# A change to a kernel

A Trainium2 kernel in raw Bass. Each change is traced through the code before it is run; then its result is given, and at the end why.

## The inputs

From the reference program:

~~~python
D_MODEL = 1024
BATCH = 1
SEQ = 256
DEPTH = 1
HEAD_DIM = 64
RMS_EPS = 1e-6
NEG_INF = -1e30
ATTN_SCALE = HEAD_DIM ** -0.5
POOL_WIDTH = 512
POOL_GROUPS = 4
POOL_GROUP_DIM = POOL_WIDTH // POOL_GROUPS
POOL_WINDOWS = (2, 4, 8, 16)
SWA_Q_HEADS = 8
SWA_KV_HEADS = 2
SWA_GROUP = SWA_Q_HEADS // SWA_KV_HEADS
SWA_WINDOW = 128
SWA_BLOCK = 128
SWA_WIDTH = SWA_Q_HEADS * HEAD_DIM
SWA_KV_WIDTH = SWA_KV_HEADS * HEAD_DIM
MOBA_HEADS = 8
MOBA_BLOCK = 256
MOBA_TOPK = 3
MOBA_Q_CHUNK = 64
MOBA_WIDTH = MOBA_HEADS * HEAD_DIM
N_BRANCH = 3
IN_SIZES = (POOL_WIDTH, POOL_WIDTH,
            SWA_WIDTH, SWA_KV_WIDTH, SWA_KV_WIDTH, SWA_WIDTH,
            MOBA_WIDTH, MOBA_WIDTH, MOBA_WIDTH, MOBA_WIDTH,
            N_BRANCH * D_MODEL)
IN_WIDTH = sum(IN_SIZES)
DEPTH_2 = 2
CHUNK = 64
LEFT_CHUNKS = 8
BAND_CHUNKS = LEFT_CHUNKS + 1
BAND = BAND_CHUNKS * CHUNK
MIX_WIDTH = D_MODEL
RWKV_WIDTH = MIX_WIDTH // 2
ATT_WIDTH = MIX_WIDTH - RWKV_WIDTH
DECAY_LORA = 64
def setup_inputs(seed=0):
    out = dict(first_inputs(seed))
    for name, value in second_inputs(seed + 1).items():
        if name != "x":
            out[name + "_2"] = value
    return out
def setup_inputs(seed=0):
    import zlib
    import numpy as np
    out = dict(_drawn_inputs(seed))
    spreads = {}
    factors = {'sink_logits': 8.0,
     'l0_a0_2': 3.565,
     'l0_k_k_2': 4.249,
     'l0_lnx_b_2': 6.618,
     'l1_pw1_b_2': 6.966,
     'l1_dw_b_2': 3.564,
     'l1_ln_b_2': 7.48,
     'l1_pw2_b_2': 4.721}
    for name, (base, spread) in spreads.items():
        noise = np.random.default_rng([zlib.crc32(name.encode()), seed]).standard_normal(out[name].shape)
        drawn = base * np.exp(spread * noise) if base else spread * noise
        out[name] = __import__('jax').numpy.asarray(drawn.astype(out[name].dtype))
    for name, factor in factors.items():
        out[name] = (out[name] * factor).astype(out[name].dtype)
    return out
~~~

## The kernel

This version passes the check below. Parts that the changes do not touch are left out, as marked.

~~~python
from contextlib import ExitStack
import math
import numpy as np
import concourse.bass as bass
from concourse import mybir
F32 = mybir.dt.float32
F32R = mybir.dt.float32r
ALU = mybir.AluOpType
ACT = mybir.ActivationFunctionType
AX_X = mybir.AxisListType.X
P = 128
T = 256
NT = T // P
DM = 1024
KC = DM // P
HD = 64
NEG = -1e30
SCALE = HD ** -0.5
UNIT = 2048
RAWS, WBUFS = 4, 3
C = 32
NCH = T // C
DECAY = math.exp(-0.5)
TAPS = 31
PAD = TAPS - 1
SHIFTS = 4
TAP_GROUPS = 8
UCOLS = 288
POOL_WINDOWS = (2, 4, 8, 16)
FF_STEPS = 16
AX, AZ, BQ, BKV, BZ, CQ, CK, CV, CZ, GATES = 0, 512, 1024, 1536, 1792, 2304, 2816, 3328, 3840, 4352
Q2, K2, V2 = 1792, 2304, 2816
def shape_constants():
    names, parts, at = {}, [], 0
    def put(name, a):
        nonlocal at
        a = np.asarray(a, np.float32)
        names[name] = (at, at + a.shape[1])
        parts.append(a)
        at += a.shape[1]
# ... lines 41 to 64 left out
    put("scan_keep", np.tile((np.arange(T) % C != 0).astype(np.float32), (P, 4)))
    return names, keep, np.ascontiguousarray(np.concatenate(parts, 1))
CONST, NKEEP, CONSTS = shape_constants()
VECS = [("norm_g", 8), ("pool_scale", 4), ("l0_norm_mix_2", 8), ("l0_shift_mu_2", 14),
# ... lines 69 to 72 left out
VROW = {}
NVROWS = 0
# ... lines 75 to 77 left out
INVERSE = [("GN", "dve"), ("GA", "dve"), ("GD", "dve"), ("AV", "act"), ("N2", "act"), ("D2", "dve"),
# ... lines 79 to 81 left out
    def __init__(self):
        self.units, self.uses, self.count, self.done = [], {}, [0] * 8, {}
        self.turn = 0
    def use(self, name, bank=None):
        if bank is None:
            bank = self.turn
            self.turn ^= 1
        assert name not in self.uses
        self.uses[name] = (bank, self.count[bank])
        self.count[bank] += 1
        return name
    def unit(self, kind, w, row, col, last):
        self.units.append((kind, w, row, col))
        self.done[len(self.units) - 1] = last
def plan():
    s = Plan()
    def norm(tag):
        for q in range(4):
            s.use(f"{tag}_t{q}", q)
    def t_units(tag, w, col, n):
        for i in range(n):
            s.unit("T", w, 0, col + 256 * i, s.use(f"{tag}{i}"))
    def nat_units(tag, w, col, banks):
        s.unit("N", w, 0, col, None)
        for b, bank in enumerate(banks):
            s.use(f"{tag}{b}", bank)
        s.unit("N", w, 512, col, f"{tag}1")
    def proj_out(tag, w):
        for c in range(2):
            nat_units(f"{tag}{c}_", w, 512 * c, (4 + 2 * c, 5 + 2 * c))
    def heads(first, n):
        for a in range(first, first + n):
            s.use(f"sc{a}", 2 + a % 2)
            s.use(f"pt{a}", 4)
            if a % 2:
                s.use(f"o{a // 2}", 5)
# ... lines 118 to 174 left out
    def ffn(tag, up, down):
        norm(tag)
        for i in range(FF_STEPS + 1):
            if i < FF_STEPS:
                s.unit("T", up, 0, 256 * i, s.use(f"up{tag}_{i}"))
            if i >= 1:
                if i == FF_STEPS:
                    for b in range(4):
                        s.use(f"dn{tag}_{b}", 4 + b)
                s.unit("D", down, 256 * (i - 1), 0, f"dn{tag}_3" if i == FF_STEPS else None)
    ffn("f0", "l0_ffn_up_2", "l0_ffn_down_2")
    norm("n4")
    for i in range(4):
        s.unit("T", "l1_pw1_2", 0, 256 * i, s.use(f"pa{i}"))
        s.unit("T", "l1_pw1_2", 0, DM + 256 * i, s.use(f"pb{i}"))
        s.use(f"taps{i}", 4 + i)
    s.use("lnm"), s.use("lnv")
    proj_out("pw", "l1_pw2_2")
    ffn("f1", "l1_ffn_up_2", "l1_ffn_down_2")
    return s
RW_ORDER = (6, 2, 3, 0, 1, 4, 5)
PRODUCTS = [(name, g) for g in range(4) for name in ("A3", "A4")]
DOWN = {"f0": "l0_ffn_down_2", "f1": "l1_ffn_down_2"}
UP = {"f0": "l0_ffn_up_2", "f1": "l1_ffn_up_2"}
GAIN = {"n0": "norm_g", "n2": "l0_norm_mix_2", "f0": "l0_norm_ffn_2", "n4": "l1_norm_mix_2",
        "f1": "l1_norm_ffn_2"}
def build(nc, A, consts_d, ext_d, out_d):
    PL = plan()
    UNITS = PL.units
    NU = len(UNITS)
    UID = {u: n for n, u in enumerate(UNITS)}
    PARTIAL = [n for n in range(NU) if PL.done[n] is None]
    def mat(name):
        a = A[name]
        return a[0] if len(a.shape) == 3 else a
    def vec(name):
        a = A[name]
        return a[0] if len(a.shape) == 2 else a
    ctx = ExitStack()
    with ctx:
        def sb(name, shape, dt=F32):
            return ctx.enter_context(nc.sbuf_tensor(name, shape, dt))
        sems = {}
        def E(name):
            if name not in sems:
                sems[name] = ctx.enter_context(nc.semaphore(name))
            return sems[name]
# ... lines 222 to 224 left out
        with ExitStack() as y_ctx:
            yh = y_ctx.enter_context(nc.sbuf_tensor("yh", [P, 12, T], F32R))
            yl = y_ctx.enter_context(nc.sbuf_tensor("yl", [P, 12, T], F32R))
# ... lines 228 to 235 left out
        ytmp = sb("ytmp", [P, 2, 512])
        extra_t = sb("extra_t", [P, 2, 512])
        thb = sb("thb", [P, 2, 514])
        with ExitStack() as split_ctx:
            xh = split_ctx.enter_context(nc.sbuf_tensor("xh", [P, KC, T], F32R))
            xl = split_ctx.enter_context(nc.sbuf_tensor("xl", [P, KC, T], F32R))
        over = sb("over", [P, 2 * KC * T])
        NSLOT = 13
        arena = sb("arena", [P, NSLOT * 1024])
        banks = ctx.enter_context(nc.psum_tensor("banks", [P, 8, 512], F32))
        def const(name):
            a, b = CONST[name]
            return cst[:, a:b]
# ... lines 249 to 251 left out
        def slot(n, count=1):
            return arena[:, n * 1024:(n + count) * 1024]
        def oslot(n, count=1):
            return over[:, n * 1024:(n + count) * 1024]
        def chunks(ap):
            return ap.rearrange("p (c t) -> p c t", t=T)
        def tiles(ap):
            return ap.rearrange("p (s n) -> p s n", s=NT)
        def vcol(name, i=0):
            return vt[:, VROW[name] + i:VROW[name] + i + 1]
        MS = small[:, 0:2]
        SS = small[:, 116:120]
        RSTD, RSQ, MHALF, NMAX = small[:, 2:4], small[:, 4:6], small[:, 6:8], small[:, 8:24]
        DEN, ES = small[:, 24:40], small[:, 40:56]
        HSCALE, EPSG, EPSL = small[:, 72:76], small[:, 76:77], small[:, 77:78]
# ... lines 267 to 289 left out
        SSG = small[:, 122:126]
# ... lines 291 to 299 left out
        def spare(low, c):
            return yover[:, (12 * low + c) * T:(12 * low + c + 4) * T]
# ... lines 302 to 307 left out
        Z = oslot(0, 2).rearrange("p (w s h d) -> p w s h d", w=2, s=NT, h=8)
# ... lines 309 to 311 left out
        WT = chunks(slot(2))
        def products(g):
            return slot((7, 9, 8, 12)[g])
        def S(c):
            place = extra_t if c < 4 else over[:, 2048:3072].rearrange("p (i n) -> p i n", i=2)
            return place[:, (c % 4) // 2, (c % 2) * 256:(c % 2) * 256 + 256]
        SA = tiles(slot(4))
        YT = chunks(LD)
        acc = chunks(slot(0, 2))
        upad = arena[:, 2048:2048 + 8 * UCOLS].rearrange("p (c t) -> p c t", t=UCOLS)
        lnsq = chunks(slot(5, 2))
        lnsd = slot(7)[:, T:2 * T]
        pw2b = slot(10)
        def shifted(i):
            at = 5120 + (i % 2) * 8 * UCOLS
            return arena[:, at:at + 8 * UCOLS].rearrange("p (j q t) -> p j q t", j=2, q=4)
        def tap_blocks(i):
            return yover[:, (i % 2) * 2048:(i % 2) * 2048 + 2048].rearrange("p (g b m) -> p g b m", g=TAP_GROUPS, m=32)
        filled = [E(f"filled{b}") for b in range(8)]
        emptied = [E(f"emptied{b}") for b in range(8)]
        def bank(name):
            return banks[:, PL.uses[name][0], :]
        def wait_full(eng, name):
            b, n = PL.uses[name]
            eng.wait_ge(filled[b], n + 1)
        def wait_empty(eng, name):
            b, n = PL.uses[name]
            eng.wait_ge(emptied[b], n + 1)
        def full(name):
            return filled[PL.uses[name][0]]
        def empty(name):
            return emptied[PL.uses[name][0]]
        def wait_unit_used(eng, u):
            if PL.done[u] is None:
                eng.wait_ge(E("unit_summed"), PARTIAL.index(u) + 1)
            else:
                wait_full(eng, PL.done[u])
        def wait_pv(eng, a):
            if a % 2:
                wait_full(eng, f"o{a // 2}")
            else:
                eng.wait_ge(E("pv_even"), a // 2 + 1)
        def head_views(a):
            kind, h = divmod(a, 8)
            hp, pair = HD * (h % 2), h // 2
            q = (bq, cq, q2)[kind][hp:hp + HD, pair, :]
            if kind == 0:
                return q, bk[hp:hp + HD, pair // 2, :], bv[:, :, HD * (h // 4):HD * (h // 4) + HD]
            return q, (ck, k2)[kind - 1][hp:hp + HD, pair, :], (cv, v2)[kind - 1][:, :, HD * h:HD * h + HD]
        def exps_done(a):
            return 3 * min(a + 1, 8) + 2 * max(0, a - 7)
        def combo_cols(g):
            tt, par = divmod(g, 2)
            return [(tt, par + 2 * i) for i in range(4)]
# ... lines 366 to 375 left out
                    sp.wait_ge(E("lo_split"), n - RAWS + 1)
                sp.dma_start(raw[:, n % RAWS, :].rearrange("p (j n) -> p j n", n=cols),
                             mat(w)[r:r + rows, c:c + cols].rearrange("(j p) n -> p j n", p=P))\
                    .then_inc(E(f"unit_loaded{n % RAWS}"), 16)
            sp.wait_ge(E("out_ready"), 2)
            sp.dma_start(out_d[0].rearrange("(s p) n -> p s n", p=P), xn[:, :, :]).then_inc(E("out_stored"), 16)
            sp.wait_ge(E("out_stored"), 16)
        @block.gpsimd
        def _(pool):
            nc.gpsimd.memset(MHALF, -0.5).then_inc(E("pool_consts"), 1)
            nc.gpsimd.memset(EPSG, 64e-5).then_inc(E("pool_consts"), 1)
            nc.gpsimd.memset(EPSL, 1e-5).then_inc(E("pool_consts"), 1)
            pool.wait_ge(E("pool_consts"), 3)
            nc.gpsimd.memset(absent_tap, 0.0).then_inc(E("absent_tap_zeroed"), 1)
            pool.wait_ge(E("absent_tap_zeroed"), 1)
            means = [0]
            def rows_rstd():
                for t in range(NT):
                    means[0] += 1
                    pool.wait_ge(E("mean_square"), means[0])
                    nc.gpsimd.tensor_tensor(RSTD[:, t:t + 1], MS[:, t:t + 1], MHALF[:, 0:1], ALU.pow)\
                        .then_inc(E("rstd_ready"), 1)
            rows_rstd()
            for name, k in VECS[1:]:
                r = VROW[name]
                pool.dma_start(vrows[r:r + k, :], vec(name).rearrange("(k c) -> k c", c=P))\
                    .then_inc(E("vectors_loaded"), 16)
            for g in range(TAP_GROUPS):
                n = min(SHIFTS, TAPS - SHIFTS * g)
                pool.dma_start(dwrows[32 * (g % 4):32 * (g % 4) + 32, P * (g // 4):P * (g // 4) + 32 * n]
                               .rearrange("b (s m) -> b s m", s=n),
                               A["l1_dw_2"][SHIFTS * g:SHIFTS * g + n, :].rearrange("s (b m) -> b s m", m=32))\
                    .then_inc(E("vectors_loaded"), 16)
            pool.dma_start(poolw, A["pool_w"][0].rearrange("g c d -> c g d")).then_inc(E("poolw_loaded"), 16)
            pool.dma_start(sinkb, bass.AP(tensor=A["sink_logits"].tensor, offset=0, ap=[[0, P], [1, 8]]))\
                .then_inc(E("sinks_loaded"), 16)
            wait_full(pool, "n0_t2")
            wait_full(pool, "n0_t3")
            pool.dma_start(pool_m, consts_d[:, CONST["pool2"][0]:CONST["pool2"][0] + 1536])\
                .then_inc(E("pool_m_loaded"), 16)
            pool.wait_ge(E("merged_lo"), 8)
            pool.dma_start(gfin, bass.AP(tensor=A["final_norm_g"].tensor, offset=0, ap=[[0, P], [1, DM]]))\
                .then_inc(E("gain_loaded"), 16)
            pool.dma_start(unfold, consts_d[:, CONST["unfold0"][0]:CONST["unfold3"][1]]).then_inc(E("unfold_loaded"), 16)
            pool.dma_start(keep, consts_d[:, CONST["scan_keep"][0]:CONST["scan_keep"][1]]).then_inc(E("keep_loaded"), 16)
            pool.dma_start(extr[:, 0:257], A["l0_rel_bias_2"]).then_inc(E("rel_loaded"), 16)
            pool.wait_ge(E("rel_loaded"), 16)
            nc.gpsimd.tensor_copy(extr[:, 257:384], extr[:, 256:257].broadcast_to([8, 127])).then_inc(E("rel_extended"), 1)
            pool.wait_ge(E("rel_extended"), 1)
            pool.dma_start(ext_d, extr).then_inc(E("rel_stored"), 16)
            for i in range(2):
                for j in range(2):
                    nc.gpsimd.memset(thb[:, i, 257 * j:257 * j + 1], 0.0).then_inc(E("shift_zeroed"), 1)
            means[0] += 1
            pool.wait_ge(E("mean_square"), means[0])
            nc.gpsimd.tensor_tensor(R12, RSQ, MHALF, ALU.pow).then_inc(E("rstd_ready"), 1)
            nc.gpsimd.tensor_tensor(RSTD, MS, MHALF, ALU.pow).then_inc(E("rstd_ready"), 1)
            pool.wait_ge(E("gained"), 4)
            pool.wait_ge(E("rel_stored"), 16)
            pool.dma_start(band, bass.AP(tensor=ext_d.tensor, offset=1, ap=[[1, P], [384, 8], [1, T]]))\
                .then_inc(E("band_loaded"), 16)
            pool.wait_ge(E("band_loaded"), 16)
            nc.gpsimd.memset(band[0:64, :, 0:64], NEG).then_inc(E("band_ready"), 1)
            wait_full(pool, "n2_t2")
            wait_full(pool, "n2_t3")
            pool.dma_start(lora[0:64, 0, :], A["l0_w2_2"]).then_inc(E("lora_loaded"), 16)
            pool.dma_start(lora[64:128, 1, :], A["l0_a2_2"]).then_inc(E("lora_loaded"), 16)
            pool.dma_start(lora[:, 2, :], A["l0_g2_2"]).then_inc(E("lora_loaded"), 16)
            wait_empty(pool, "bo0")
            wait_empty(pool, "bo1")
            for c in range(4):
                nc.gpsimd.tensor_scalar(chunks(bonus)[:, c, :], chunks(bonus)[:, c, :], vcol("l0_lnx_b_2", c), None,
                                        ALU.add).then_inc(E("bonus_shifted"), 1)
            pool.wait_ge(E("bonus_shifted"), 4)
            wait_empty(pool, "gg0")
            wait_empty(pool, "gg1")
            nc.gpsimd.tensor_tensor(bonus, bonus, gT, ALU.mult).then_inc(E("bonus_gated"), 1)
            pool.wait_ge(E("bonus_gated"), 1)
            for c in range(4):
                nc.gpsimd.tensor_scalar(chunks(gT)[:, c, :], chunks(gT)[:, c, :], vcol("l0_lnx_w_2", c), None,
                                        ALU.mult).then_inc(E("gates_folded"), 1)
            rows_rstd()
            for c in range(8):
                nc.gpsimd.memset(upad[:, c, 0:PAD], 0.0).then_inc(E("pad_zeroed"), 1)
                nc.gpsimd.memset(upad[:, c, PAD + T:UCOLS], 0.0).then_inc(E("pad_zeroed"), 1)
            pool.dma_start(pw2b, bass.AP(tensor=A["l1_pw2_b_2"].tensor, offset=0, ap=[[0, P], [1, DM]]))\
                .then_inc(E("pw2b_loaded"), 16)
            pool.wait_ge(E("ln_lo"), 4)
            pool.dma_start(gfin, bass.AP(tensor=A["final_norm_2"].tensor, offset=0, ap=[[0, P], [1, DM]]))\
                .then_inc(E("gain_loaded"), 16)
            rows_rstd()
        @block.scalar
        def _(act):
            chain = [0]
            unit = [0]
            ysplit = [0]
            def mark(ins):
                chain[0] += 1
                ins.then_inc(E("act_steps"), 1)
            def sync():
                act.wait_ge(E("act_steps"), chain[0])
            def split(u):
                if u >= NU:
                    return
                act.wait_ge(E(f"unit_loaded{u % RAWS}"), 16 * (u // RAWS + 1))
                if u >= WBUFS:
                    wait_unit_used(act, u - WBUFS)
                nc.scalar.activation(wh[:, u % WBUFS, :], raw[:, u % RAWS, :], ACT.Copy).then_inc(E("hi_split"), 1)
            def next_unit():
                split(unit[0] + 2)
                unit[0] += 1
            def copy_out(dst, name, cols=512, scale=1.0):
                wait_full(act, name)
                src = bank(name)[:, 0:cols]
                if len(dst.shape) == 3:
                    src = src.rearrange("p (a b) -> p a b", a=dst.shape[1])
                nc.scalar.activation(dst, src, ACT.Copy, scale=scale).then_inc(empty(name), 1)
            def squares(residual=None, gain=False):
                order = [(0, 0), (0, 1), (1, 0), (1, 1)]
                if residual and not residual.startswith("dn"):
                    order = [(0, 0), (1, 0), (0, 1), (1, 1)]
                for t, c in order:
                    if residual:
                        wait_empty(act, f"{residual}_{2 * t + c}" if residual.startswith("dn") else f"{residual}{c}_{t}")
                    nc.scalar.activation(scratch[:, t * DM + c * 512:t * DM + c * 512 + 512],
                                         xn[:, t, 512 * c:512 * c + 512], ACT.Square, scale=DM ** -0.5,
                                         accum_out=SS[:, 2 * t + c:2 * t + c + 1]).then_inc(E("squares_summed"), 1)
                    if gain:
                        act.wait_ge(E("gained"), 2 * c + t + 1)
                        h = slice(t * DM + c * 512, t * DM + c * 512 + 512)
                        nc.scalar.activation(slot(6, 2)[:, h], gained[:, h], ACT.Square, scale=DM ** -0.5,
                                             accum_out=SSG[:, 2 * t + c:2 * t + c + 1]).then_inc(E("squares_summed"), 1)
            def split_norm(tag):
                for q in range(4):
                    wait_full(act, f"{tag}_t{q}")
                    for i in range(2):
                        k = 2 * q + i
                        nc.scalar.activation(xh[:, k, :], bank(f"{tag}_t{q}")[:, i * T:(i + 1) * T], ACT.Copy,
                                             scale=vcol(GAIN[tag], k)).then_inc(E("norm_hi"), 1)
            def silu_tanh(name, k):
                wait_full(act, name)
                if k >= 2:
                    wait_empty(act, f"{'abc'[k // 2 - 1]}z{k % 2}")
                nc.scalar.activation(thb[:, k % 2, 0:512], bank(name), ACT.Tanh, scale=0.5).then_inc(E("silu_tanh"), 1)
            def split_y(chunk, n, use):
                k = ysplit[0]
                ysplit[0] += 1
                wait_empty(act, use)
                nc.scalar.activation(yh[:, chunk:chunk + n, :], chunks(ytmp[:, k % 2, 0:n * T]), ACT.Copy)\
                    .then_inc(E("y_hi"), 1)
            def exps(a):
                act.wait_ge(E("neg_max"), a + 1)
                k = a % 8
                m = NMAX[:, 2 * k:2 * k + 2]
                for i, (lo, hi) in enumerate(((0, P), (P, 384))):
                    nc.scalar.activation(att[:, a % 2, lo:hi], att[:, a % 2, lo:hi], ACT.Exp, bias=m[:, i:i + 1],
                                         accum_out=DEN[:, 2 * k + i:2 * k + i + 1]).then_inc(E("exp_done"), 1)
                if a < 8:
                    nc.scalar.activation(ES[:, 2 * k:2 * k + 2], m, ACT.Exp, bias=sinkb[:, a:a + 1])\
                        .then_inc(E("exp_done"), 1)
            def heads_step(s, base, n, with_unit=True):
                if 1 <= s <= n:
                    a = base + s - 1
                    wait_full(act, f"pt{a}")
                    if a >= 2:
                        wait_pv(act, a - 2)
                    nc.scalar.activation(ptb[:, a % 2, :], bank(f"pt{a}")[:, 0:384], ACT.Copy).then_inc(emptied[4], 1)
                if with_unit:
                    next_unit()
                if s < n:
                    exps(base + s)
# ... lines 547 to 603 left out
            def step():
                s = next(heads, None)
                if s is None:
                    next_unit()
                else:
                    heads_step(s, 0, 16)
# ... lines 610 to 679 left out
                                ins = nc.scalar.activation(chunks(dst)[:, c, :], bank(f"{tag}{i}")[:, j * T:(j + 1) * T],
                                                           ACT.Tanh, scale=0.5, bias=bias[:, c:c + 1])
                                if j:
                                    ins.then_inc(empty(f"{tag}{i}"), 1)
                                else:
                                    mark(ins)
                    for i in range(2):
                        copy_out(gT[:, 512 * i:512 * i + 512], f"gg{i}")
                elif n == 2:
                    wait_empty(act, "rw2")
                    wait_empty(act, "rw3")
                    for c in range(4):
                        mark(nc.scalar.activation(chunks(kk)[:, c, :], kT[:, c, :], ACT.Copy, scale=vcol("l0_k_k_2", c)))
                    sync()
                    nc.scalar.activation(rk, kk, ACT.Square).then_inc(E("kk_squares"), 1)
                elif n == 3:
                    wait_full(act, "kn")
                    nc.scalar.activation(rk[:, 0:T], bank("kn")[:, 0:T], ACT.Sqrt).then_inc(empty("kn"), 1)
                elif n == 5:
                    act.wait_ge(E("prev_log"), 1)
                    nc.scalar.activation(Pc, Lc, ACT.Exp).then_inc(E("decay_exps"), 1)
                    nc.scalar.activation(Pinv, Lc, ACT.Exp, scale=-1.0).then_inc(E("decay_exps"), 1)
                    nc.scalar.activation(Pprev, Pprev, ACT.Exp).then_inc(E("decay_exps"), 1)
                    nc.scalar.activation(pcs[:, :], Lc[:, C - 1::C], ACT.Exp).then_inc(E("decay_exps"), 1)
            for n in range(7, 10):
                heads_step(n, 16, 8, with_unit=False)
            for name, dst in (("an", An), ("vn", Vn), ("kn", Kn), ("bn", Bn)):
                copy_out(dst[:, 0, :], f"nat_{name}0")
                copy_out(dst[:, 1, :], f"nat_{name}1")
            next_unit()
            for pair in range(2):
                for name, who in INVERSE:
                    for g in (2 * pair, 2 * pair + 1):
                        if who != "act":
                            continue
                        ts = tset[g % 2]
                        use = f"{name}_{g}"
                        if name == "AV":
                            wait_full(act, use)
                            tt, par = divmod(g, 2)
                            nc.scalar.activation(Z[:, 1, tt, par::2, :],
                                                 bank(use)[:, 0:256].rearrange("p (h d) -> p h d", h=4), ACT.Copy)\
                                .then_inc(empty(use), 1)
                        else:
                            copy_out(ts[{"N2": 5, "N4": 0, "D4": 1, "D8": 5, "Z1": 0, "EZ": 1}[name]], use)
            for i in range(2):
                copy_out(WT[:, :, i * P:(i + 1) * P], f"wt{i}")
            for i in range(2):
                copy_out(YT[:, :, i * P:(i + 1) * P], f"y{i}")
            for i in range(2):
                h = slice(512 * i, 512 * i + 512)
                wait_empty(act, f"gm{i}")
                nc.scalar.activation(slot(7)[:, h], slot(2)[:, h], ACT.Square).then_inc(E("gn_squares"), 1)
            wait_full(act, "gv")
            nc.scalar.activation(slot(9)[:, 0:T], bank("gv")[:, 0:T], ACT.Sqrt, scale=1.0 / HD, bias=EPSG)\
                .then_inc(empty("gv"), 1)
            next_unit()
            for i in range(2):
                act.wait_ge(E("rwkv_out"), i + 1)
                nc.scalar.activation(yh[:, 2 * i:2 * i + 2, :], chunks(slot(2))[:, 2 * i:2 * i + 2, :], ACT.Copy)\
                    .then_inc(E("rwkv_hi"), 1)
            for _ in range(2):
                next_unit()
            def ffn(tag, k0, residual):
                split_norm(tag)
                squares(residual)
                for i in range(FF_STEPS + 1):
                    if i < FF_STEPS:
                        next_unit()
                        k = k0 + i
                        name = f"up{tag}_{i}"
                        wait_full(act, name)
                        if k >= 2:
                            act.wait_ge(E("hidden_lo"), k - 1)
                        nc.scalar.activation(ytmp[:, k % 2, :], bank(name), ACT.Relu).then_inc(empty(name), 1)
                        wait_empty(act, name)
                        if i >= 3:
                            wait_unit_used(act, UID[("D", DOWN[tag], 256 * (i - 3), 0)])
                        nc.scalar.activation(yh[:, 2 * (i % 3):2 * (i % 3) + 2, :], chunks(ytmp[:, k % 2, :]),
                                             ACT.Square).then_inc(E("hidden_hi"), 1)
                    if i >= 1:
                        next_unit()
            ffn("f0", 0, "wp")
            squares("dnf0")
            split_norm("n4")
            def shift_rows(i):
                act.wait_ge(E("glu"), i + 1)
                if i >= 2:
                    wait_full(act, f"taps{i - 2}")
                for q in range(4):
                    for r in range(SHIFTS):
                        act.dma_start(shifted(i)[32 * r:32 * r + 32, :, q, 0:UCOLS - SHIFTS],
                                      upad[32 * q:32 * q + 32, 2 * i:2 * i + 2, r:r + UCOLS - SHIFTS])\
                            .then_inc(E(f"rows_shifted{i % 2}"), 16)
            def taps_out(i):
                wait_full(act, f"taps{i}")
                for j in range(2):
                    c = 2 * i + j
                    nc.scalar.activation(acc[:, c, :], bank(f"taps{i}")[:, j * T:(j + 1) * T], ACT.Identity, scale=0.5,
                                         bias=vcol("l1_dw_b_2", c)).then_inc(empty(f"taps{i}") if j else E("convolved"), 1)
            for i in range(4):
                next_unit()
                if i:
                    shift_rows(i - 1)
                for tag, dst, fn, scale, bias in (("pa", ytmp, ACT.Identity, 1.0, lambda c: vcol("l1_pw1_b_2", c)),
                                                  ("pb", thb, ACT.Tanh, 0.5, lambda c: hb[:, c:c + 1])):
                    if tag == "pb":
                        next_unit()
                    wait_full(act, f"{tag}{i}")
                    for j in range(2):
                        ins = nc.scalar.activation(dst[:, 0, j * T:(j + 1) * T], bank(f"{tag}{i}")[:, j * T:(j + 1) * T],
                                                   fn, scale=scale, bias=bias(2 * i + j))
                        if j:
                            ins.then_inc(empty(f"{tag}{i}"), 1)
                        else:
                            mark(ins)
                if i >= 2:
                    taps_out(i - 2)
            shift_rows(3)
            taps_out(2)
            taps_out(3)
            for k in range(4):
                if k == 3:
                    wait_empty(act, "lnm")
                else:
                    act.wait_ge(E("ln_centred"), k + 1)
                nc.scalar.activation(lnsq[:, 2 * k:2 * k + 2, :], acc[:, 2 * k:2 * k + 2, :], ACT.Square)\
                    .then_inc(E("ln_squares"), 1)
            wait_full(act, "lnv")
            nc.scalar.activation(lnsd, bank("lnv")[:, 0:T], ACT.Sqrt, scale=1.0 / DM, bias=EPSL).then_inc(empty("lnv"), 1)
            def ln_tanh(k):
                act.wait_ge(E("ln_divided"), k + 1)
                for c in (2 * k, 2 * k + 1):
                    nc.scalar.activation(lnsq[:, c, :], acc[:, c, :], ACT.Tanh, scale=hln[:, c:c + 1],
                                         bias=hln[:, 8 + c:9 + c]).then_inc(E("ln_tanh"), 1)
            def ln_hi(k):
                act.wait_ge(E("ln_silu"), k + 1)
                nc.scalar.activation(xh[:, 2 * k:2 * k + 2, :], lnsq[:, 2 * k:2 * k + 2, :], ACT.Copy, scale=0.5)\
                    .then_inc(E("ln_hi"), 1)
            ln_tanh(0), ln_tanh(1), ln_hi(0), ln_hi(1)
            ln_tanh(2), ln_tanh(3), ln_hi(2), ln_hi(3)
            for _ in range(4):
                next_unit()
            ffn("f1", FF_STEPS, "pw")
            squares("dnf1")
        @block.vector
        def _(dve):
            chain = [0]
            unit = [0]
            ysplit = [0]
            def mark(ins):
                chain[0] += 1
                ins.then_inc(E("dve_steps"), 1)
                return chain[0]
            def sync(n=None):
                dve.wait_ge(E("dve_steps"), n or chain[0])
            def split(u):
                if u >= NU:
                    return
                dve.wait_ge(E("hi_split"), u + 1)
                if u >= WBUFS:
                    wait_unit_used(dve, u - WBUFS)
                nc.vector.tensor_tensor(wl[:, u % WBUFS, :], raw[:, u % RAWS, :], wh[:, u % WBUFS, :].bitcast(F32),
                                        ALU.subtract).then_inc(E("lo_split"), 1)
            def next_unit():
                split(unit[0] + 2)
                unit[0] += 1
            summed, norms = [0], [0]
            xsplits = [0]
            def mean_squares(t):
                dve.wait_ge(E("squares_summed"), summed[0] + 2 * t + 2)
                return nc.vector.tensor_scalar(MS[:, t:t + 1], SS[:, 2 * t:2 * t + 1], SS[:, 2 * t + 1:2 * t + 2], 1e-6,
                                               ALU.add, ALU.add)
            def rstd_of(t):
                norms[0] += 1
                dve.wait_ge(E("rstd_ready"), norms[0])
                return RSTD[:, t:t + 1]
            def scale_rows(last=False):
                for t in range(NT):
                    mean_squares(t).then_inc(E("mean_square"), 1)
                for t in range(NT):
                    if last:
                        nc.vector.scalar_tensor_tensor(out=xn[:, t, :], in0=xn[:, t, :], scalar=rstd_of(t),
                                                       in1=gfin, op0=ALU.mult, op1=ALU.mult).then_inc(E("out_ready"), 1)
                    else:
                        nc.vector.tensor_scalar(scratch[:, t * DM:(t + 1) * DM], xn[:, t, :], rstd_of(t), None,
                                                ALU.mult).then_inc(E("rows_scaled"), 1)
                summed[0] += 4
            def squared_rstds():
                for t in range(NT):
                    mark(mean_squares(t))
                sync()
                mark(nc.vector.reciprocal(RSQ, MS))
                summed[0] += 4
            def split_norm(tag, qs=range(4)):
                for q in qs:
                    xsplits[0] += 2
                    dve.wait_ge(E("norm_hi"), xsplits[0])
                    for i in range(2):
                        k = 2 * q + i
                        ins = nc.vector.scalar_tensor_tensor(
                            out=xl[:, k, :], in0=bank(f"{tag}_t{q}")[:, i * T:(i + 1) * T], scalar=vcol(GAIN[tag], k),
                            in1=xh[:, k, :].bitcast(F32), op0=ALU.mult, op1=ALU.subtract)
                        if i:
                            ins.then_inc(empty(f"{tag}_t{q}"), 1)
                        else:
                            mark(ins)
            def silu(name, k):
                dve.wait_ge(E("silu_tanh"), k + 1)
                nc.vector.scalar_tensor_tensor(out=sz[k // 2][:, 2 * (k % 2):2 * (k % 2) + 2, :],
                                               in0=chunks(thb[:, k % 2, 0:512]), scalar=1.0, in1=chunks(bank(name)),
                                               op0=ALU.add, op1=ALU.mult).then_inc(empty(name), 1)
            def split_y(chunk, n):
                k = ysplit[0]
                ysplit[0] += 1
                dve.wait_ge(E("y_hi"), k + 1)
                nc.vector.tensor_tensor(yl[:, chunk:chunk + n, :], chunks(ytmp[:, k % 2, 0:n * T]),
                                        yh[:, chunk:chunk + n, :].bitcast(F32), ALU.subtract).then_inc(E("y_lo"), 1)
# ... lines 898 to 925 left out
            def probabilities(a):
                k = a % 8
                dve.wait_ge(E("exp_done"), exps_done(a))
                den = DEN[:, 2 * k:2 * k + 2]
                if a < 8:
                    mark(nc.vector.tensor_tensor(den, den, ES[:, 2 * k:2 * k + 2], ALU.add))
                    sync()
                mark(nc.vector.reciprocal(den, den))
                sync()
                for i, (lo, hi) in enumerate(((0, P), (P, 384))):
                    nc.vector.tensor_scalar(att[:, a % 2, lo:hi], att[:, a % 2, lo:hi], den[:, i:i + 1], None, ALU.mult)\
                        .then_inc(E("probs_ready"), 1)
# ... lines 938 to 955 left out
            def heads_after(s, base, n):
                if s < n:
                    probabilities(base + s)
# ... lines 959 to 983 left out
            def step():
                if head[0] < 18:
                    heads_step(head[0], 0, 16)
            def after():
                next_unit()
                heads_after(head[0], 0, 16)
                head[0] += 1
# ... lines 991 to 1147 left out
            def by_chunk(ap):
                return ap.rearrange("p (c t) -> p c t", t=C)
# ... lines 1150 to 1162 left out
            def four(ap):
                return ap.rearrange("p (h t) -> p h t", h=4)
            def masked(dst, use, mask, last=True):
                m = const(mask).rearrange("p (o t) -> p o t", o=1).broadcast_to([P, 4, P])
                ins = nc.vector.tensor_tensor(four(dst), four(bank(use)), m, ALU.mult)
                if last:
                    ins.then_inc(empty(use), 1)
                else:
                    mark(ins)
# ... lines 1172 to 1249 left out
            def halves_of(ap):
                return [ap[:, 0:512], ap[:, 512:1024]]
# ... lines 1252 to 1268 left out
            def ffn(tag, k0):
                for i in range(FF_STEPS + 1):
                    if i < FF_STEPS:
                        next_unit()
                        k = k0 + i
                        hid = ytmp[:, k % 2, :]
                        dve.wait_ge(E("hidden_hi"), k + 1)
                        mark(nc.vector.tensor_tensor(hid, hid, hid, ALU.mult))
                        sync()
                        nc.vector.tensor_tensor(yl[:, 2 * (i % 3):2 * (i % 3) + 2, :], chunks(hid),
                                                yh[:, 2 * (i % 3):2 * (i % 3) + 2, :].bitcast(F32), ALU.subtract)\
                            .then_inc(E("hidden_lo"), 1)
                        if i == 0:
                            squared_rstds()
                    if i >= 1:
                        next_unit()
                sync()
                for s in range(NT):
                    for c in range(2):
                        name = f"dn{tag}_{2 * s + c}"
                        wait_full(dve, name)
                        nc.vector.scalar_tensor_tensor(out=xn[:, s, 512 * c:512 * c + 512], in0=bank(name),
                                                       scalar=RSQ[:, s:s + 1], in1=xn[:, s, 512 * c:512 * c + 512],
                                                       op0=ALU.mult, op1=ALU.add).then_inc(empty(name), 1)
# ... lines 1293 to 1295 left out
            dve.wait_ge(E("pad_zeroed"), 16)
            def glu(i):
                wait_empty(dve, f"pa{i}")
                wait_empty(dve, f"pb{i}")
                nc.vector.scalar_tensor_tensor(out=upad[:, 2 * i:2 * i + 2, PAD:PAD + T], in0=chunks(thb[:, 0, 0:512]),
                                               scalar=1.0, in1=chunks(ytmp[:, 0, :]), op0=ALU.add, op1=ALU.mult)\
                    .then_inc(E("glu"), 1)
            def build_taps(i):
                if i >= 2:
                    wait_full(dve, f"taps{i - 2}")
                weights = dwt[:, :].rearrange("p (g b o) -> p g b o", g=TAP_GROUPS, o=1)[:, :, 8 * i:8 * i + 8, :]
                eye = const("eye32").rearrange("p (a b m) -> p a b m", a=1, b=1)
                nc.vector.tensor_tensor(tap_blocks(i), eye.broadcast_to([P, TAP_GROUPS, 8, 32]),
                                        weights.broadcast_to([P, TAP_GROUPS, 8, 32]), ALU.mult)\
                    .then_inc(E("taps_built"), 1)
            for i in range(4):
                next_unit()
                next_unit()
                build_taps(i)
                glu(i)
            wait_full(dve, "lnm")
            def on_pairs(col):
                return col.rearrange("p (o t) -> p o t", o=1).broadcast_to([P, 2, T])
# ... lines 1319 to 1328 left out
            def ln_divide(k):
                nc.vector.tensor_tensor(acc[:, 2 * k:2 * k + 2, :], acc[:, 2 * k:2 * k + 2, :], on_pairs(lnsd), ALU.mult)\
                    .then_inc(E("ln_divided"), 1)
            def ln_silu(k):
                dve.wait_ge(E("ln_tanh"), 2 * k + 2)
                for c in (2 * k, 2 * k + 1):
                    mark(nc.vector.tensor_scalar(acc[:, c, :], acc[:, c, :], vcol("l1_ln_w_2", c), vcol("l1_ln_b_2", c),
                                                 ALU.mult, ALU.add))
                sync()
                nc.vector.scalar_tensor_tensor(out=lnsq[:, 2 * k:2 * k + 2, :], in0=lnsq[:, 2 * k:2 * k + 2, :], scalar=1.0,
                                               in1=acc[:, 2 * k:2 * k + 2, :], op0=ALU.add, op1=ALU.mult)\
                    .then_inc(E("ln_silu"), 1)
            def ln_lo(k):
                dve.wait_ge(E("ln_hi"), k + 1)
                nc.vector.scalar_tensor_tensor(out=xl[:, 2 * k:2 * k + 2, :], in0=lnsq[:, 2 * k:2 * k + 2, :], scalar=0.5,
                                               in1=xh[:, 2 * k:2 * k + 2, :].bitcast(F32), op0=ALU.mult,
                                               op1=ALU.subtract).then_inc(E("ln_lo"), 1)
# ... lines 1346 to 1357 left out
        def _(pe):
# ... lines 1359 to 1361 left out
            def take(name):
                b, n = PL.uses[name]
                assert n == seen[b], name
                seen[b] += 1
                if n:
                    pe.wait_ge(emptied[b], n)
                return bank(name)
            def give(ins, name):
                ins.then_inc(full(name), 1)
            def wait_chunk(source, k):
                if source == "merged":
                    pe.wait_ge(E("merged_lo"), k + 1)
                elif source == "ln":
                    pe.wait_ge(E("ln_lo"), k // 2 + 1)
                elif source == "rwkv":
                    pe.wait_ge(E("rwkv_lo"), k // 2 + 1)
                elif source:
                    wait_empty(pe, f"{source}_t{k // 2}")
            def three(out, hh, hl, mh, ml, start, stop):
                mm(out, hh, mh, start=start, stop=False)
                mm(out, hh, ml, start=False, stop=False)
                return mm(out, hl, mh, start=False, stop=stop)
            def arrived(u):
                assert u == unit[0], (u, unit)
                unit[0] += 1
                pe.wait_ge(E("hi_split"), u + 1)
                pe.wait_ge(E("lo_split"), u + 1)
            def w_views(u, cols):
                return (wh[:, u % WBUFS, :].rearrange("p (j n) -> p j n", n=cols),
                        wl[:, u % WBUFS, :].rearrange("p (j n) -> p j n", n=cols))
# ... lines 1392 to 1439 left out
            def proj_out(tag, ah, al, source=None, norm=None):
                for c in range(2):
                    for half in range(2):
                        nat_unit((f"{tag}{c}_0", f"{tag}{c}_1"), half, ah, al, None if c else source)
                        if norm and c and not half:
                            row_transposes(norm, tag, 0)
                if norm:
                    row_transposes(norm, tag, 1)
            rows_scaled = [0]
            def norm_transposes(tag):
                for s in range(NT):
                    rows_scaled[0] += 1
                    pe.wait_ge(E("rows_scaled"), rows_scaled[0])
                    for q in range(4):
                        out = take(f"{tag}_t{q}") if s == 0 else bank(f"{tag}_t{q}")
                        for i in range(2):
                            k = 2 * q + i
                            ins = nc.tensor.transpose(out[:, i * T + s * P:i * T + s * P + P],
                                                      scratch[:, s * DM + k * P:s * DM + k * P + P], ident)
                        if s:
                            give(ins, f"{tag}_t{q}")
            def row_transposes(tag, residual, c):
                for q in (2 * c, 2 * c + 1):
                    out = take(f"{tag}_t{q}")
                    for s in range(NT):
                        wait_empty(pe, f"{residual}{c}_{s}")
                        for i in range(2):
                            k = 2 * q + i
                            ins = nc.tensor.transpose(out[:, i * T + s * P:i * T + s * P + P],
                                                      xn[:, s, k * P:k * P + P], ident)
                    give(ins, f"{tag}_t{q}")
# ... lines 1471 to 1539 left out
            def step():
                s = next(heads, None)
                if s is not None:
                    heads_step(s, 0, 16)
                if s == 7:
                    wait_empty(pe, "cq0"), wait_empty(pe, "cq1"), wait_empty(pe, "ck0"), wait_empty(pe, "ck1")
                if s == 9:
                    wait_empty(pe, "cv0"), wait_empty(pe, "cv1")
# ... lines 1548 to 1582 left out
            def head_rows(use, src):
                out = take(use)
                for p in range(4):
                    if use == "gv":
                        pe.wait_ge(E("gn_squares"), p // 2 + 1)
                    ins = mm(out[32 * p:32 * p + 32, 0:T], head_ones[:, 48:80], src[:, p * T:(p + 1) * T],
                             start=True, stop=True)
                give(ins, use)
            def unfold_rows(use, src):
                for i in range(2):
                    out = take(f"{use}{i}")
                    for j in range(2):
                        p = 2 * i + j
                        ins = mm(out[:, j * T:(j + 1) * T], unfold[:, p * P:(p + 1) * P], src[:, 0:T], start=True, stop=True)
                    give(ins, f"{use}{i}")
# ... lines 1598 to 1638 left out
            def htile(ap, tt, h):
                hp = HD * (h % 2)
                return ap[hp:hp + HD, (h // 2) * T + tt * P:(h // 2) * T + tt * P + P]
# ... lines 1642 to 1657 left out
                            def m(ap):
                                return ap[:, i * P:(i + 1) * P]
# ... lines 1660 to 1693 left out
                def both_parities(one):
                    for p in range(4):
                        last = [one(p, par) for par in range(2)]
                    return last
                def state_mm(left, right, start):
                    def one(p, par):
                        h = 2 * p + par
                        hc = slice(h * HD, (h + 1) * HD)
                        return mm(bank(f"st{'eo'[par]}{c}")[HD * par:HD * par + HD, p * HD:(p + 1) * HD],
                                  left[rows, tt, hc], right[rows, tt, hc], start=start and p == 0, stop=not start and p == 3)
                    return one
                def recalled(p, par):
                    hp = HD * par
                    return mm(outs[par][rows, p * HD:(p + 1) * HD], WT[hp:hp + HD, p, c * C:(c + 1) * C],
                              S(c)[hp:hp + HD, p * HD:(p + 1) * HD], start=True, stop=True)
# ... lines 1709 to 1733 left out
                def answers(left, off, start):
                    for i in range(4):
                        for par in range(2):
                            h, hp = 2 * i + par, HD * par
                            mm(out[hp:hp + HD, i * P:(i + 1) * P], left[:, tt, h * HD:(h + 1) * HD],
                               products(2 * tt + par)[:, off + i * P:off + (i + 1) * P],
                               start=start and i == 0, stop=False)
# ... lines 1741 to 1765 left out
            def ffn(tag, k0):
                for i in range(FF_STEPS + 1):
                    if i < FF_STEPS:
                        t_unit(f"up{tag}_{i}", None if i else tag, halves=not i)
                    if i == 0:
                        continue
                    u, j = unit[0], i - 1
                    arrived(u)
                    h, l = w_views(u, DM)
                    pe.wait_ge(E("hidden_lo"), k0 + j + 1)
                    buf = 2 * (j % 3)
                    for s in range(NT):
                        for c in range(2):
                            b = 4 + 2 * s + c
                            if j == 0:
                                pe.wait_ge(emptied[b], PL.uses[f"dn{tag}_{2 * s + c}"][1])
                                seen[b] += 1
                            for k in range(2):
                                cs, rs = slice(512 * c, 512 * c + 512), slice(s * P, (s + 1) * P)
                                ins = three(banks[:, b, :], yh[:, buf + k, rs], yl[:, buf + k, rs], h[:, k, cs], l[:, k, cs],
                                            j == 0 and k == 0, j == FF_STEPS - 1 and k == 1)
                            if j == FF_STEPS - 1:
                                give(ins, f"dn{tag}_{2 * s + c}")
                    if j < FF_STEPS - 1:
                        ins.then_inc(E("unit_summed"), 1)
            ffn("f0", 0)
            norm_transposes("n4")
            def conv_taps(i):
                pe.wait_ge(E("taps_built"), i + 1)
                pe.wait_ge(E(f"rows_shifted{i % 2}"), 256 * (i // 2 + 1))
                out = take(f"taps{i}")
                for j in range(2):
                    for g in range(TAP_GROUPS):
                        for q in range(4):
                            ins = mm(out[32 * q:32 * q + 32, j * T:(j + 1) * T], tap_blocks(i)[:, g, 4 * j + q, :],
                                     shifted(i)[:, j, q, SHIFTS * g:SHIFTS * g + T], start=g == 0, stop=g == TAP_GROUPS - 1)
                give(ins, f"taps{i}")
            for i in range(4):
                t_unit(f"pa{i}", None if i else "n4")
# ... lines 1805 to 1809 left out
            def channel_sums(first):
                for c in range(first, first + 4):
                    if c % 2:
                        wait_empty(pe, f"taps{c // 2}")
                    else:
                        pe.wait_ge(E("convolved"), c // 2 + 1)
                    ins = mm(out[:, 0:T], ones, acc[:, c, :], start=c == 0, stop=c == 7)
                return ins
# ... lines 1818 to 1828 left out
_OUT = ((1, T, DM), "float32")
def kernel(**inputs):
# ... lines 1831 to 1834 left out
    for name, value in inputs.items():
        a = np.ascontiguousarray(value)
        arrays[f"in_{name}"] = a
        A[name] = nc.dram_tensor(f"in_{name}", a.shape, mybir.dt.from_np(a.dtype), kind="ExternalInput").ap()
    arrays["shape_constants"] = CONSTS
    consts_d = nc.dram_tensor("shape_constants", CONSTS.shape, F32, kind="ExternalInput").ap()
    ext_d = nc.dram_tensor("rel_bias_extended", (8, 384), F32, kind="Internal").ap()
    out_d = nc.dram_tensor("out", _OUT[0], F32, kind="ExternalOutput").ap()
# ... lines 1843 to 1845 left out
~~~

## The check

Each version is built for the chip and then run in the instruction-level simulator with its race detector on. The run must end, and the outputs must be finite and agree with the reference within bounds. A version can fail by a data race, a semaphore race, a deadlock, NaN or inf, wrong values, a read of memory that it has not written, or a refusal by the build. The simulator fills memory that was never written with NaN and refuses most reads of bytes that still belong to an earlier tile.

## Change 1, to the kernel above

~~~diff
--- before.py
+++ after.py
@@ -458,6 +458,15 @@
             for c in range(8):
                 nc.gpsimd.memset(upad[:, c, 0:PAD], 0.0).then_inc(E("pad_zeroed"), 1)
                 nc.gpsimd.memset(upad[:, c, PAD + T:UCOLS], 0.0).then_inc(E("pad_zeroed"), 1)
+            for i in range(4):
+                pool.wait_ge(E("glu"), i + 1)
+                if i >= 2:
+                    wait_full(pool, f"taps{i - 2}")
+                for q in range(4):
+                    for r in range(SHIFTS):
+                        pool.dma_start(shifted(i)[32 * r:32 * r + 32, :, q, 0:UCOLS - SHIFTS],
+                                       upad[32 * q:32 * q + 32, 2 * i:2 * i + 2, r:r + UCOLS - SHIFTS])\
+                            .then_inc(E(f"rows_shifted{i % 2}"), 16)
             pool.dma_start(pw2b, bass.AP(tensor=A["l1_pw2_b_2"].tensor, offset=0, ap=[[0, P], [1, DM]]))\
                 .then_inc(E("pw2b_loaded"), 16)
             pool.wait_ge(E("ln_lo"), 4)
@@ -762,15 +771,6 @@
             ffn("f0", 0, "wp")
             squares("dnf0")
             split_norm("n4")
-            def shift_rows(i):
-                act.wait_ge(E("glu"), i + 1)
-                if i >= 2:
-                    wait_full(act, f"taps{i - 2}")
-                for q in range(4):
-                    for r in range(SHIFTS):
-                        act.dma_start(shifted(i)[32 * r:32 * r + 32, :, q, 0:UCOLS - SHIFTS],
-                                      upad[32 * q:32 * q + 32, 2 * i:2 * i + 2, r:r + UCOLS - SHIFTS])\
-                            .then_inc(E(f"rows_shifted{i % 2}"), 16)
             def taps_out(i):
                 wait_full(act, f"taps{i}")
                 for j in range(2):
@@ -780,7 +780,7 @@
             for i in range(4):
                 next_unit()
                 if i:
-                    shift_rows(i - 1)
+                    act.wait_ge(E("glu"), i)
                 for tag, dst, fn, scale, bias in (("pa", ytmp, ACT.Identity, 1.0, lambda c: vcol("l1_pw1_b_2", c)),
                                                   ("pb", thb, ACT.Tanh, 0.5, lambda c: hb[:, c:c + 1])):
                     if tag == "pb":
@@ -795,7 +795,6 @@
                             mark(ins)
                 if i >= 2:
                     taps_out(i - 2)
-            shift_rows(3)
             taps_out(2)
             taps_out(3)
             for k in range(4):
~~~

### Trace

1. The diff has four hunks.
 - Hunk 1 (gpsimd): after the 16 `pad_zeroed` memsets and before the `pw2b` load, adds four trips of `wait glu`, a `taps{i-2}` wait from i = 2, and 16 DMAs from `upad` to `shifted(i)`. They increment `rows_shifted{i%2}` by 16.
 - Hunk 2 (scalar): deletes `shift_rows`, which held the same waits and DMAs.
 - Hunk 3 (scalar): `shift_rows(i - 1)` in the GLU loop becomes `act.wait_ge(E("glu"), i)`.
 - Hunk 4 (scalar): deletes `shift_rows(3)` before `taps_out(2)`.

2. Operands of the moved DMAs. The destination is 32 partitions from 32r, j = 2, and 284 columns. The source is 32 partitions from 32q, chunks 2i and 2i+1, columns r to r+284. For r = 3 the end is 287, inside `UCOLS` = 288. For i = 3 the chunks are 6 and 7 of 8. Both sides are F32 in SBUF, so there is no cast, no transpose and no PSUM. Each DMA has 64 contiguous runs of 1136 bytes. The partition is dim 0 and the later dims stay inside the row. The Trainium skill (DMA: Bandwidth & Descriptors) allows a plain copy from the GpSimd queue. Legal as written.

3. Semaphore arithmetic. One trip issues 4 × 4 = 16 DMAs, giving 256.
 - Trip 0 brings `rows_shifted0` to 256 and trip 2 brings it to 512. Trip 1 brings `rows_shifted1` to 256 and trip 3 to 512.
 - The PE waits `256 * (i // 2 + 1)`, that is 256, 256, 512, 512.
 - Could increments of trip 2 fill the count for trip 0? Pool does not issue trip 2 until `wait_full(pool, "taps0")`. The PE gives `taps0` only after its own wait for 256, and at that point only 256 can exist, so the full value means all 16 landed. Trip 3 behind `taps1` is the same. The skill's warning about two DMAs sharing a semaphore concerns partial counts. Here the wait is for the full sum of everything that can be issued, so it holds.

4. Source bytes of the DMAs. `upad` is arena 2048 to 4351. The pads 0:30 and 286:288 come from the Pool memsets. The DVE does `dve.wait_ge(E("pad_zeroed"), 16)` before any `glu(i)`, and `glu(i)` writes columns 30 to 285 and then increments `glu`. Does Pool, which now both memsets and issues DMAs, read its own memset bytes too early? It first waits `glu >= i + 1`, reached only after the DVE saw all 16 memsets complete. The DMA therefore has both pad and body written. The wait `pool.wait_ge(E("glu"), i + 1)` closes it.

5. Destination bytes. `shifted(0)` is arena 5120 to 7423 and `shifted(1)` is 7424 to 9727, so slots 5 to 9. Earlier ACT uses there include `slot(6, 2)`, `slot(7)[:, h]` and `slot(9)[:, 0:T]`. The old issuer was ACT itself; now Pool must be ordered after these uses. `glu(0)` runs after `wait_empty(dve, "pb0")`. ACT increments that at completion of its `pb0` activation, behind all its RWKV and FFN work in a strict FIFO. That activation in turn waited for the PE's `pb0`, behind all earlier PE reads. DVE work before `glu(0)` is likewise earlier in its queue. Pool's wait on `glu` >= 1 therefore collects the three engines' earlier accesses.

6. Reuse of the shifted buffers. At trip 2 the buffer of trip 0 is rewritten. Pool waits for `taps0` full, after the last matmul reading it. Trip 3 waits for `taps1`. Later ACT writes `lnsq` into 5120 to 7167 after `taps_out(3)` waited for `taps3`. The PE reached that after `rows_shifted1` >= 512 and after `conv_taps(2)`. `lnsd` at 7424 to 7679 comes after `lnv` full, later still. These have the same protection whichever engine issued the copies.

7. Waits lost on ACT. `shift_rows(i-1)` carried `glu >= i`, protecting `ytmp[:, 0]` and `thb[:, 0]`, which `glu(i-1)` reads before ACT overwrites them.
 - The replacement waits for 1, 2 and 3 on trips 1, 2 and 3, the same values at the same place, before the `pa` write.
 - `shift_rows(2)` on trip 3 also waited for `taps0` full. The following ACT writes on that trip before `taps_out(1)` are `ytmp`, `wh` and `thb`, which taps do not touch. `taps_out(1)` then waits for `taps1`, and `taps_out(0)` on trip 2 waited for `taps0`.
 - `shift_rows(3)` waited for `glu >= 4` and `taps1`. What could then overtake `glu(3)`? Next on ACT come `acc` writes (arena 0 to 2047, not `upad`), behind `taps2`. Everything after `taps_out(3)` is behind `taps3`, which is behind trip 3's DMAs, which are behind `glu >= 4`. The first `ytmp` write in `ffn("f1")` is thus ordered after `glu(3)`.

8. Could Pool's new waits make a cycle?
 - Trip 0 needs `glu(0)`, which needs `pa0`, `pb0` and `taps_built`, none of them behind `rows_shifted`.
 - Trip 2 needs `glu(2)` and `taps0`. `taps0` needs trip 0's DMAs, already issued. `build_taps(2)` on the DVE needs `taps0` too, and Pool is not asked for anything in between.
 - Trip 3 needs `glu(3)` and `taps1`, which needs trip 1. `build_taps(3)` needs the same `taps1`. No trip waits for a later one.
 - PE lines 1805 to 1809, with the placing of `conv_taps`, are left out, but they are unchanged and saw the same DMAs. ACT's old issue of trip i came after its `pb{i}` work, and Pool's does not come later in dependency terms.

9. Work delayed behind the new loop on Pool. The `pw2b` load, the second `gfin` load and the last `rows_rstd()` now follow four `glu` waits.
 - `gfin` was already behind `ln_lo >= 4`, itself after the taps, so it is unchanged in effect, and the last `rows_rstd()` follows it.
 - `pw2b` is the live question: does the DVE wait on `pw2b_loaded` before `glu(3)`? The printed GLU loop, with `glu` and `build_taps`, holds no such wait, nor do the printed layer-norm lines. The reader of the bias is in a left-out part. Lines 1293 to 1295 stand before `pad_zeroed` and are unseen. Nothing printed puts a `pw2b` consumer before the convolution.
 - Slot 10 starts at 10240, above 9727, so the delayed load does not collide with the shifts.
 - `rows_rstd()` for `n4` stands before the memsets and is not delayed.

10. Hazards of the other queue. The copies use software descriptors on GpSimd. The Trainium skill (SBUF) says DVE 2-port operations can starve descriptor writing, which costs time but ends when the operation ends. At 64 runs per DMA neither descriptor limit is near. `rows_shifted` is now incremented from Pool's queue only, and the `filled` counts that Pool waits on rise in PE order only.

11. Weighing. The riskiest new access is the first Pool-issued write into arena 5120 to 9727. `wait_empty(dve, "pb0")` followed by `glu` closes it. The ACT buffer guard survives as `act.wait_ge(E("glu"), i)`. The residual doubt is an unseen early wait on `pw2b_loaded`, which would hang. The forecast is a pass.

Verdict before the run: it passes the check (chance of passing: 90 in 100).

### Result

The version passed the check. It also gave the right result on a Trainium2 chip.

## Why change 1 passed

A near version failed with a data race:

~~~text
RaceCondition: Single-core race (core 0)
WRITE(ytmp) without proper synchronization with prior op READ(ytmp) which is DVE instruction #583, but this WRITE is only synchronized with DVE instructions through #580.
Prior Instruction I-2968 : DVE TensorScalarPtr wait:S[emptied1]>=53 out=[dt.float32@arena_set+2078:[[13312, 128], [288, 2], [1, 256]]] in=[dt.float32@thb_set:[[1028, 128], [1, 512]], 1, dt.float32@ytmp_set:[[1024, 128], [1, 512]]] op0=AluOpType.add reverse0=False op1=AluOpType.mult reverse1=False apply_transpose=False is_tensor_scalar_addr=False is_scalar_tensor_tensor=True is_tensor_tensor_scan=False negate_second_output=False  update:S[glu]++1
[cut]
~~~

From that version to this one:

~~~diff
--- before.py
+++ after.py
@@ -780,4 +780,6 @@
             for i in range(4):
                 next_unit()
+                if i:
+                    act.wait_ge(E("glu"), i)
                 for tag, dst, fn, scale, bias in (("pa", ytmp, ACT.Identity, 1.0, lambda c: vcol("l1_pw1_b_2", c)),
                                                   ("pb", thb, ACT.Tanh, 0.5, lambda c: hb[:, c:c + 1])):
~~~

The easiest place to break was `ytmp[:, 0, ...]` and `thb[:, 0, ...]`. Scalar rewrites them on every trip, and `glu(i)` on Vector reads both. The `wait_full` on `pa{i}` shows that the PE filled the bank, but not that `glu(i-1)` has read the buffers. The bank is emptied by Scalar itself, so it says nothing about Vector's read.

Before the change, `shift_rows(i - 1)` opened with a wait on `glu`, which protected the buffers although it stood there for the copies. The change moves the copies to Pool and keeps `act.wait_ge(E("glu"), i)` ahead of the `pa` activation.

The near version lacks exactly that line. Its message gives a WRITE(ytmp) against Vector's READ in I-2968, which updates `S[glu]++1`. The output offset 2078 is 2048 + 30, so the read is `glu(0)`. The writer is not named; it is likely the trip 1 `pa` activation. The deciding rule, that a rewrite must wait for the other engine's read, comes from the message and from the skill's overview of independent engines.

The copies stay ordered too: Pool waits for `glu >= i + 1`, from trip 2 also for `taps{i-2}`, and the PE waits for the full 256 or 512.

The trace in hindsight. The forecast was right. Step 7 decided it: it found the `glu` wait that left with `shift_rows` and matched it to the replacement, with values 1, 2 and 3 on trips 1, 2 and 3. Step 9 rested partly on left-out lines for the reader of `pw2b`; the pass shows that no wait there hangs. Step 8 leaned on the unseen placing of `conv_taps`, and the completed run settles that as well.

To carry over. When a helper that issues DMAs moves to another engine, list the waits it carried on the old engine and check which later writes there still need them, here the rewrite of `ytmp` and `thb` after `glu`.
